# A change to a kernel

A Trainium2 kernel in raw Bass. Each change is traced through the code before it is run; then its result is given, and at the end why.

## The inputs

From the reference program:

~~~python
D_MODEL = 1024
BATCH = 1
SEQ = 512
DEPTH = 1
POOL_WIDTH = D_MODEL // 2
POOL_WINDOWS = (2, 4, 8, 16)
N_POOL_GROUPS = len(POOL_WINDOWS)
POOL_GROUP = POOL_WIDTH // N_POOL_GROUPS
N_HEADS = 8
HEAD_DIM = 64
ATTN_WIDTH = N_HEADS * HEAD_DIM
MOBA_BLOCK = 256
MOBA_TOPK = 3
Q_CHUNK = 32
D_FF = 4 * D_MODEL
N_BRANCHES = 2
IN_WIDTH = POOL_WIDTH + 3 * ATTN_WIDTH + N_BRANCHES * D_MODEL
EPS = 1e-6
NEG = -1e30
DEPTH_2 = 2
N_MIXERS = 2
N_DIFF_LAYERS = (DEPTH_2 + 1) // 2
N_SWA_LAYERS = DEPTH_2 // 2
DIFF_HEADS = 8
DIFF_HEAD_DIM = D_MODEL // DIFF_HEADS // 2
DIFF_Q_BLOCK = 128
SWA_Q_HEADS = 16
SWA_KV_HEADS = 4
SWA_GROUP = SWA_Q_HEADS // SWA_KV_HEADS
SWA_HEAD_DIM = D_MODEL // SWA_Q_HEADS
WINDOW = 128
SWA_BLOCK = WINDOW
ROPE_DIM = 64
ROPE_THETA = 10000.0
D_FF_2 = 2816
CONV_WIDTH = 3
PLE_DIM = 256
_drawn_inputs = setup_inputs
def setup_inputs(seed=0):
    out = dict(first_inputs(seed))
    for name, value in second_inputs(seed + 1).items():
        if name != "x":
            out[name + "_2"] = value
    return out
def setup_inputs(seed=0):
    import zlib
    import numpy as np
    out = dict(_drawn_inputs(seed))
    spreads = {}
    factors = {'norm_mix_pre': 3.202,
     'b_gate': 25.634,
     'pool_scale': 11.615,
     'norm_mix_post': 11.205,
     'norm_mlp_pre': 17.527,
     'norm_mlp_post': 13.638,
     'ple_norm_2': 52.101,
     'diff_lambda_2': 5.525,
     'diff_subln_2': 9.155,
     'swa_sinks_2': 29.904,
     'ffn_conv_b_2': 14.106,
     'attn_norm_2': 2.691,
     'ffn_norm_2': 5.331}
    for name, (base, spread) in spreads.items():
        noise = np.random.default_rng([zlib.crc32(name.encode()), seed]).standard_normal(out[name].shape)
        drawn = base * np.exp(spread * noise) if base else spread * noise
        out[name] = __import__('jax').numpy.asarray(drawn.astype(out[name].dtype))
    for name, factor in factors.items():
        out[name] = (out[name] * factor).astype(out[name].dtype)
    return out
~~~

## The kernel

This version passes the check below. Parts that the changes do not touch are left out, as marked.

~~~python
from contextlib import ExitStack
import numpy as np
import concourse.bass as bass
from concourse import mybir
F = mybir.dt.float32
R = mybir.dt.float32r
I32 = mybir.dt.int32
ACT = mybir.ActivationFunctionType
ALU = mybir.AluOpType
AX = mybir.AxisListType.X
S = 512
NC = 8
EPS = 1e-6
BIG = 3.0e38
NU = 6
LOOK = 4
NP = 3
NT = 5
AHEAD = 0.4
MARGIN = 0.2
LATER = (1.5, 4.0)
FF2 = 22
V_COLS = {}
def vec_layout():
    at = 0
    for name, n in (("mix_pre", 8), ("b_gate", 16), ("pool_scale", 4), ("mix_post", 8), ("mlp_pre", 8),
                    ("mlp_post", 8), ("attn", 16), ("ffn", 16), ("ple", 16), ("final", 8), ("subln", 1),
                    ("cw", 264), ("cb", 88), ("sinks", 16), ("invf", 1), ("sgn", 1), ("qs", 4),
                    ("icnt", 64)):
        V_COLS[name] = at
        at += n
    return at
NV = vec_layout()
class Signal:
    def __init__(self, name):
        self.name, self.sem, self.n, self.at = name, None, 0, {}
    def mark(self, key, by=1):
        self.n += by
        self.at[key] = self.n
        return self.sem, by
class Lane:
    def __init__(self, e):
        self.e, self.seen = e, {}
    def wait_ge(self, signal, key):
        value = 0 if isinstance(self.e, Count) else signal.at[key]
        if self.seen.get(signal.name, 0) < value:
            self.seen[signal.name] = value
            self.e.wait_ge(signal.sem, value)
class Count:
    def wait_ge(self, *a, **k):
        return self
# ... lines 52 to 55 left out
    def __init__(self, views):
        self.views, self.free = dict(enumerate(views)), [(i, ()) for i in range(len(views))]
    def get(self):
        assert self.free, "no buffer is free"
        i, events = self.free.pop(0)
        return i, self.views[i], tuple(events)
    def release(self, i, *events):
        self.free.append((i, events))
    def lend(self, views, *events):
        for v in views:
            i = len(self.views)
            self.views[i] = v
            self.free.append((i, events))
    def take_back(self, first):
        gone = [x for x in self.free if x[0] >= first]
        self.free = [x for x in self.free if x[0] < first]
        assert len(gone) == len(self.views) - first
        for i, _ in gone:
            del self.views[i]
        return tuple(t for _, ts in gone for t in ts)
def program(nc, A, out):
    with ExitStack() as ctx:
# ... lines 78 to 80 left out
        for s in m.signals.values():
            s.sem = ctx.enter_context(nc.semaphore(s.name))
# ... lines 83 to 92 left out
class Machine:
    def __init__(self, nc, ctx):
        def sb(name, shape, dt):
            return ctx.enter_context(nc.sbuf_tensor(name, shape, dt))
        self.ra = sb("ra", [128, 32, 2, S], R)
        self.h = sb("h", [128, NC, S], F)
        self.raw = sb("raw", [128, NP, 2, S], F)
        self.fa = sb("fa", [128, 8, S], F)
# ... lines 101 to 107 left out
        self.vec = sb("vec", [128, NV], F)
# ... lines 109 to 113 left out
        self.banks = [ctx.enter_context(nc.psum_tensor(f"b{i}", [128, S], F)) for i in range(8)]
        self.parked = nc.dram_tensor("parked", (2, 128, NC, S), F, kind="Internal").ap()
# ... lines 116 to 119 left out
    def sig(self, name):
        return self.signals.setdefault(name, Signal(name))
    def hl(self, i):
        return self.ra[:, i, 0, :], self.ra[:, i, 1, :]
    def vc(self, name, i):
        return self.vec[:, V_COLS[name] + i:V_COLS[name] + i + 1]
STB = 7
SWAP = [(i + 16) % 32 for i in range(32)]
TWO_PI = 2 * np.pi
MAGIC = 1.5 * 2.0 ** 23
def piece(x, bits=12):
    m, ex = np.frexp(x)
    return float(np.ldexp(np.round(m * 2.0 ** bits), int(ex) - bits))
# ... lines 133 to 137 left out
    for n, (kind, a) in enumerate(table):
# ... lines 139 to 157 left out
            w.wait_ge(*a)
def gpsimd_program(e, m, table):
    w = Lane(e)
    w_high, w_low, low, els = (m.sig(k) for k in ("w_high", "w_low_p", "low_p", "elem_p"))
    for n, (kind, a) in enumerate(table):
        if kind == "constants":
            e.memset(m.ident[:, :], 0.0).then_inc(*els.mark((n, 0)))
            e.memset(m.ones[:, :], 1.0).then_inc(*els.mark((n, 1)))
            w.wait_ge(els, (n, 0))
            e.affine_select(out=m.ident[:, :], in_=m.ident[:, :], compare_op=ALU.not_equal, fill=1.0, base=0,
                            pattern=[[-1, 128]], channel_multiplier=1).then_inc(*els.mark(n))
        elif kind == "split":
            src, (wh, wl), landed, unit_used = a
            w.wait_ge(*landed)
            w.wait_ge(w_high, n)
            e.tensor_tensor(wl, src, wh.bitcast(F), ALU.subtract).then_inc(*w_low.mark(n))
        elif kind == "rest" and a[4] == "p":
            dl, dh, src, rounded = a[:4]
            w.wait_ge(*rounded)
            e.tensor_tensor(dl, src, dh.bitcast(F), ALU.subtract).then_inc(*low.mark(n))
        elif kind == "sum_square" and a[3] == "p":
            q, squared, sum_ready = a[:3]
            w.wait_ge(*squared)
            w.wait_ge(*sum_ready)
            e.tensor_tensor(m.ssq[:, :], m.ssq[:, :], q, ALU.add).then_inc(*els.mark(n))
        elif kind == "rope" and a[6] == "p":
            sh, t1, sr = a[0], a[1], a[5]
            w.wait_ge(m.sig("rope_v"), (n, 0))
            w.wait_ge(*a[9])
            e.tensor_tensor(sh, sh, sr, ALU.mult).then_inc(*els.mark((n, 0)))
            w.wait_ge(m.sig("rope_v"), (n, 1))
            w.wait_ge(els, (n, 0))
            e.tensor_tensor(t1, t1, sh, ALU.add).then_inc(*els.mark(n))
        elif kind == "silu":
            z, y, conv = a
            w.wait_ge(m.sig("act"), n)
            e.tensor_tensor(y, y, z, ALU.mult).then_inc(*els.mark(n))
        elif kind == "normalize" and a[2] == "p":
            p, su, _, inverse = a
            w.wait_ge(*inverse)
            e.tensor_scalar(p, p, su, 1.0, ALU.mult, ALU.mult).then_inc(*els.mark(n))
def scalar_program(e, m, table):
    w = Lane(e)
    w_high, high, square, act, soft = (m.sig(k) for k in ("w_high", "high", "square", "act", "soft_a"))
    for n, (kind, a) in enumerate(table):
        if kind == "warm":
            w.wait_ge(*a[0])
            e.activation(m.sm[:, 94:95], m.ones[:, 0:1], ACT.Copy).then_inc(*act.mark(n))
        elif kind == "split":
            src, (wh, wl), landed, unit_used = a
            w.wait_ge(*landed)
            if unit_used is not None:
                w.wait_ge(*unit_used)
            e.activation(wh, src, ACT.Copy).then_inc(*w_high.mark(n))
        elif kind == "round":
            dst, src, made, free, scale = a
            for t in made + free:
                w.wait_ge(*t)
            if scale != 1.0:
                e.activation(src, src, ACT.Copy, scale=scale).then_inc(*high.mark((n, 0)))
                w.wait_ge(high, (n, 0))
            e.activation(dst, src, ACT.Copy).then_inc(*high.mark(n))
        elif kind == "input_high":
            uh, src, g, made, free = a
            for t in made + free:
                w.wait_ge(*t)
            e.activation(uh, src, ACT.Copy, scale=g).then_inc(*high.mark(n))
        elif kind == "square_first":
            src, made, sum_free = a
            for t in made + sum_free:
                w.wait_ge(*t)
            e.activation(m.ssq[:, :], src, ACT.Square).then_inc(*square.mark(n))
        elif kind == "copy_rb":
            spread_done, free = a
            w.wait_ge(*spread_done)
            for t in free:
                w.wait_ge(*t)
            e.activation(m.rb[:, :], m.banks[STB][:, :], ACT.Copy).then_inc(*act.mark(n))
        elif kind == "sine":
            dst, r, reduced, which = a
            w.wait_ge(*reduced)
            e.activation(dst, r, ACT.Sin).then_inc(*act.mark(n))
        elif kind == "exp_diff":
            for c, (b, dst, nm, su, max_done, free) in enumerate(a):
                w.wait_ge(*max_done)
                for t in free:
                    w.wait_ge(*t)
                e.activation(dst, m.banks[b][:, :], ACT.Exp, bias=nm,
                             accum_out=su).then_inc(*soft.mark((n, c)))
        elif kind == "exp":
            p, nm, su, min_done = a
# ... lines 249 to 260 left out
        elif kind == "sigmoid":
            z, bias, made = a
            w.wait_ge(*made)
            if bias is None:
                e.activation(z, z, ACT.Sigmoid).then_inc(*act.mark(n))
            else:
                e.activation(z, z, ACT.Sigmoid, bias=bias).then_inc(*act.mark(n))
        elif kind == "copy_out":
            dst, b, made, free = a
            w.wait_ge(*made)
            for t in free:
                w.wait_ge(*t)
            e.activation(dst, m.banks[b][:, :], ACT.Copy).then_inc(*act.mark(n))
        elif kind == "square_relu":
            z, made = a
            w.wait_ge(*made)
            e.activation(z, z, ACT.Square).then_inc(*act.mark(n))
        elif kind == "lambda":
            z, landed = a
            w.wait_ge(m.sig("stat_v"), (n, 1))
            e.activation(z[:, 386:388], z[:, 384:386], ACT.Exp).then_inc(*act.mark(n))
        elif kind == "square_of":
            q, z, z_done, free = a
            w.wait_ge(*z_done)
            for t in free:
                w.wait_ge(*t)
            e.activation(q, z, ACT.Square).then_inc(*square.mark(n))
        elif kind == "conv_one":
            y, z, mid, cb, z_done, free = a
            w.wait_ge(*z_done)
            for t in free:
                w.wait_ge(*t)
            e.activation(y, z, ACT.Identity, scale=mid, bias=cb).then_inc(*act.mark(n))
        elif kind == "silu":
            z, y, conv = a
            w.wait_ge(*conv)
            e.activation(z, y, ACT.Sigmoid).then_inc(*act.mark(n))
def tensor_program(e, m, table):
    w = Lane(e)
    mm, score, turned, pv, stat = (m.sig(k) for k in ("mm", "score", "turned", "pv", "stat_t"))
    for n, (kind, a) in enumerate(table):
        if kind == "mm":
# ... lines 303 to 309 left out
            for j, (b, c) in enumerate(places):
# ... lines 311 to 314 left out
                if stop or j == len(places) - 1:
                    last.then_inc(*mm.mark((n, j)))
        elif kind == "hold" and a[0] == "pe":
            for t in a[1]:
                w.wait_ge(*t)
# ... lines 320 to 378 left out
def vector_program(e, m, table):
# ... lines 380 to 382 left out
    for n, (kind, a) in enumerate(table):
        if kind == "hold" and a[0] == "dve":
            for t in a[1]:
                w.wait_ge(*t)
# ... lines 387 to 431 left out
        elif kind == "angles":
# ... lines 433 to 460 left out
            else:
                x = e.tensor_scalar(r, r, 3.1415925, -3.1415925, ALU.min, ALU.max)
            x.then_inc(*rope.mark(n))
        elif kind == "sine":
            dst, r, reduced, which = a
            if which:
                w.wait_ge(m.sig("act"), n)
                e.tensor_scalar(dst, dst, m.vc("sgn", 0), None, ALU.mult).then_inc(*rope.mark(n))
        elif kind == "row_max":
# ... lines 470 to 513 left out
        elif kind in ("turn_low", "out_low"):
# ... lines 515 to 603 left out
        elif kind == "lambda":
            z, landed = a
            w.wait_ge(*landed)
            L = z[:, 0:256].rearrange("p (a b c) -> p a b c", a=2, b=2)
# ... lines 608 to 610 left out
            e.reduce_sum(z[:, 384:386], z[:, 256:384].rearrange("p (a b) -> p a b", b=64),
                         AX).then_inc(*stat.mark((n, 1)))
            w.wait_ge(m.sig("act"), n)
            e.tensor_tensor(m.lam, z[:, 387:388], z[:, 386:387], ALU.subtract).then_inc(*stat.mark((n, 2)))
            w.wait_ge(stat, (n, 2))
# ... lines 616 to 672 left out
def piece_time(n):
    return 0.16 + 0.53 * n / S
PSUM_READS = ("scaled_out", "scaled_q", "relu", "gated", "accumulate", "residual", "out_copy", "out_scale", "final",
# ... lines 676 to 689 left out
    if kind in ("row_max", "mask_min", "exp", "normalize", "turn_high", "turn_low", "combine"):
# ... lines 691 to 695 left out
    if kind in ("reciprocal", "sum_ratio", "sink_column", "eps_sums"):
# ... lines 697 to 699 left out
    if kind in ("rope", "residual_norm", "fold_rope", "lambda"):
# ... lines 701 to 706 left out
class Schedule:
    def __init__(self, m, A, out, units):
        self.m, self.plan, self.units, self.rows = m, units, [], []
        self.last = {}
        self.clock = dict(pe=0.0, ve=0.0, ac=0.0, gp=0.0)
        self.begun, self.ended = [], {}
        build(self, m, A, out)
    def row(self, kind, *args):
        self.rows.append((kind, args))
        self.begun.append(self.time_of(args))
        return len(self.rows) - 1
    def time_of(self, events):
        if isinstance(events, tuple):
            if len(events) == 2 and isinstance(events[0], Signal):
                name, key = events[0].name, events[1]
                if (name, key) in self.ended:
                    return self.ended[(name, key)]
                return self.begun[key[0] if isinstance(key, tuple) else key]
            return max([self.time_of(x) for x in events], default=0.0)
        return 0.0
    def done(self, engine, name, key):
        n = key[0] if isinstance(key, tuple) else key
        kind, args = self.rows[n]
        start = max(self.clock[engine], self.begun[n] + 0.06)
        took = duration(kind, engine, args)
        self.begun[n] = self.ended[(name, key)] = start + took
        self.clock[engine] = start + max(0.06, took - (0.0 if engine in ("pe", "gp") else 0.09))
        self.last[engine] = (self.m.sig(name), key)
        return self.last[engine]
    def now(self, engine):
        return (self.last[engine],) if engine in self.last else ()
class Flow:
    def __init__(self, sc):
        self.sc, self.products, self.waiting = sc, None, []
    def add(self, process):
        step = next(process, None)
        if step is not None:
            self.waiting.append((*step, process))
    def resume(self, entry):
        self.waiting.remove(entry)
        self.add(entry[3])
    def run(self, products):
        self.products = products
        sc, more = self.sc, True
        while self.waiting or more:
            ripe = []
            for entry in self.waiting:
                events = entry[2]()
                if events is not None:
                    ripe.append((sc.time_of(tuple(events)), entry))
            now = sc.clock["pe"]
            side = [x for x in ripe if x[1][1] != "pe" and x[0] <= now + AHEAD]
            if side:
# ... lines 760 to 766 left out
            if more:
                step = next(self.products, "end")
                if step == "end":
                    more = False
                    continue
                if step != "idle" or len(self.waiting) != before:
                    continue
            assert ripe, "no step can be taken"
            self.resume(min(ripe, key=lambda x: x[0])[1])
def build(sc, m, A, out):
    h, fa, sm, banks, vec, hl, vc = m.h, m.fa, m.sm, m.banks, m.vec, m.hl, m.vc
    row, done, now, plan = sc.row, sc.done, sc.now, sc.plan
    rope, cr, sr = m.rope, m.cr, m.sr
    U_A = [hl(i) for i in range(8)]
    U_B = [hl(24 + i) for i in range(8)]
    U = list(U_A)
    WS = [hl(8 + i) for i in range(NU)]
# ... lines 784 to 791 left out
    def put_weights(k):
        slot = k % NP
        name, i = plan[k]
        sig = m.sig(f"raw{slot}")
        landed_of[k] = (sig, row("weights", slot, A[name][i], slot_split[slot], sig))
    def put_split(u):
        k = u // 2
        slot = k % NP
        n = row("split", m.raw[:, slot, u % 2, :], WS[u % NU], landed_of[k], unit_used.get(u - NU))
        done("ac", "w_high", n)
        unit_tok[u] = done("gp", "w_low_p", n)
        if u % 2:
            slot_split[slot] = unit_tok[u]
            if k + NP < len(plan):
                put_weights(k + NP)
    def next_unit(name, idx):
        u = st["used"]
        st["used"] += 1
        if u % 2 == 0:
            sc.units.append((name, idx // 2))
        if plan is None:
            return u, WS[u % NU], None
        assert plan[u // 2] == (name, idx // 2), (plan[u // 2], name, idx)
        while st["split"] < min(total, u + 1 + min(LOOK, 1 + u)):
            put_split(st["split"])
            st["split"] += 1
        return u, WS[u % NU], unit_tok[u]
    flow = Flow(sc)
    launch = flow.add
    def rot(l):
        b = l.pop(0)
        l.append(b)
        return b
    def banks_of(lb, n):
        if None in [bank_free[b] for b in lb[:n]]:
            return None
        bs = [rot(lb) for _ in range(n)]
        freed = tuple(t for b in bs for t in bank_free[b])
        for b in bs:
            bank_free[b] = None
        return bs, freed
    def multiply(unit, places, x, freed, start, stop, evac=None):
        u, parts, split_done = unit
        xh, xl, xt = x
        n = row("mm", parts, split_done, (xh, xl), tuple(xt), places, freed, start, stop)
        unit_used[u] = done("pe", "mm", (n, len(places) - 1))
        if stop:
            for j, (b, _) in enumerate(places):
                evac(j, b, (m.sig("mm"), (n, j)))
    def linear(name, G, K, rhs, ntiles, evac, lb, first=0):
        kk = 4 // G
        base = first * K // 4
        for g in range(ntiles // G):
            got = banks_of(lb, G)
            while got is None:
                yield "idle"
                got = banks_of(lb, G)
            bs, freed = got
            for ku in range(K // kk):
                unit = next_unit(name, base + g * (K // kk) + ku)
                for q in range(kk):
                    k = ku * kk + q
                    while rhs(k) is None:
                        yield "idle"
                    places = tuple((b, (q * G + j) * 128) for j, b in enumerate(bs))
                    multiply(unit, places, rhs(k), freed, k == 0, k == K - 1,
# ... lines 858 to 860 left out
    def linear_pairs(name, rhs, ntiles, evac, lb):
        for j in range(ntiles):
            if j % 2 == 0:
                unit = next_unit(name, j // 2)
            got = banks_of(lb, 1)
            while got is None:
                yield "idle"
                got = banks_of(lb, 1)
            (b,), freed = got
            for k in range(2):
                while rhs(k) is None:
                    yield "idle"
                multiply(unit, ((b, (2 * k + j % 2) * 128),), rhs(k), freed, k == 0, k == 1,
                         lambda _, b, t: evac(j, b, t))
                freed = ()
                yield
    T = Pool([m.tmp[:, i, :] for i in range(NT)])
    T.lend([m.gbuf[:, i, :] for i in range(4)])
    def take_back(first):
        gone, n = [], len(T.views) - first
        while True:
            gone += [x for x in T.free if x[0] >= first]
            T.free = [x for x in T.free if x[0] < first]
            if len(gone) == n:
                break
            yield "idle"
        for i, _ in gone:
            del T.views[i]
        return tuple(t for _, ts in gone for t in ts)
    def parts_of(dst, src, made, eng, free, tell, scale=1.0):
        dh, dl = dst
        yield 0, "ac", lambda: (*made, *free())
        hi = done("ac", "high", row("round", dh, src, tuple(made), tuple(free()), scale))
        yield 0, eng, lambda: (hi,)
        n = row("rest", dl, dh, src, hi, eng)
        tell(done("ve", "low_v", n) if eng == "v" else done("gp", "low_p", n))
    stat = dict(sum_free=(), rb_use=(), cols={})
    def rstd_cols(parts, D, col, eps=None):
        n = row("columns", tuple(parts), bank_free[STB], D, col, stat["cols"].get(col, ()), eps)
        done("pe", "stat_t", n)
        bank_free[STB] = ((m.sig("stat_v"), (n, 0)),)
        stat["cols"][col] = (done("ve", "stat_v", n),)
        return stat["cols"][col][0]
    def spread(col, rooted):
        n = row("spread", col, rooted, bank_free[STB])
        bank_free[STB] = None
        return done("pe", "stat_t", n)
    def norm(slots, sums=None, rank=-3, keep=False, two=False):
        return dict(slots=slots, tok=[None] * NC, n=0, sum=None, rb=None, spread=None, last=False, sums=sums, rank=rank, keep=keep, two=two)
    def rhs_of(x):
        return lambda k: (*x["slots"][k], x["tok"][k]) if x["tok"][k] else None
    def square(x, src, made, then=None):
        yield 0, "ac", lambda: (made,) if x["n"] == 0 or (x["sum"] and T.free) else None
        x["n"] += 1
        if x["n"] == 1:
            x["sum"] = done("ac", "square", row("square_first", src, (made,), stat["sum_free"]))
            x["left"] = NC - 1
            if then:
                then(x["sum"])
            return
        i, q, free = T.get()
        s = done("ac", "square", row("square_of", q, src, made, free))
        if then:
            then(s)
        if x["left"] == 1 and x["two"]:
            launch(root(x, (i, q, s)))
            return
        yield 0, "v", lambda: (s, x["sum"])
        eng = "v" if x["left"] == 1 else x["sums"] or ("p" if sc.clock["gp"] + 0.5 < sc.clock["ve"] else "v")
        n = row("sum_square", q, s, x["sum"], eng)
        x["sum"] = done("ve", "elem_v", n) if eng == "v" else done("gp", "elem_p", n)
        T.release(i, x["sum"])
        x["left"] -= 1
        if x["left"] == 0:
            launch(root(x))
    def root(x, more=None):
        made = (x["sum"], more[2]) if more else (x["sum"],)
        yield x["rank"], "pe", lambda: None if bank_free[STB] is None else (*made, *bank_free[STB])
        v = rstd_cols(((m.ssq, x["sum"]), *([more[1:]] if more else [])), 1024.0, 0)
        stat["sum_free"] = now("pe")
        if more:
            T.release(more[0], *now("pe"))
        yield x["rank"], "pe", lambda: None if bank_free[STB] is None else (v, *bank_free[STB])
        x["spread"] = t = spread(0, v)
        if x["last"]:
            return
        if x["keep"]:
            x["rb"] = t
            return
        yield 0, "ac", lambda: (t, *stat["rb_use"])
        x["rb"] = done("ac", "act", row("copy_rb", t, stat["rb_use"]))
        bank_free[STB] = (x["rb"],)
    def scaled(x, b, tok, need=3):
        yield 0, "v", lambda: (tok, x["rb"]) if x["rb"] and len(T.free) >= need else None
        i, z, free = T.get()
        v = done("ve", "evac", row("scaled_out", z, b, x["rb"], free, tok))
        bank_free[b] = stat["rb_use"] = (v,)
        return i, z, v
    nin = [0]
    def load(dst, src, *before, after=None):
        sig = m.sig(f"in{nin[0]}")
        nin[0] += 1
        n = row("load", sig, dst, src, before)
        sc.begun[n] += 3.0 if after is None else after
        return (sig, n)
    h_tok = [(load(h[:, 0, :], A["x"][:, 0, :], after=0.0),)]
    t_vec = load(vec[:, :], A["vec"], after=0.0)
    for i, (a, b) in enumerate(((1, 2), (2, 4), (4, 6), (6, 8))):
        if plan and i < NP:
            put_weights(i)
        h_tok += [(load(h[:, a:b, :], A["x"][:, a:b, :], after=(1.0, 3.0, 6.0, 7.5)[i]),)] * (b - a)
    t_cst = load(m.mask[:, 0:S], A["alibi"])
    n = row("constants")
    row("warm", (m.sig("elem_p"), (n, 1)))
    t_id = done("gp", "elem_p", n)
    row("hold", "pe", (t_id,))
    row("hold", "dve", (t_id,))
    row("hold", "act", (t_vec,))
    row("hold", "dve", (t_vec,))
    def make_u(x, k, gain, free):
        uh, ul = x["slots"][k]
        g = vc(*gain)
        yield 0, "ac", lambda: (*h_tok[k], *free)
        rounded = done("ac", "high", row("input_high", uh, h[:, k, :], g, h_tok[k], tuple(free)))
        yield 0, "v", lambda: (rounded,)
        n = row("input_low", (uh, ul), h[:, k, :], g, rounded, h_tok[k], tuple(free))
        x["tok"][k] = (done("ve", "low_v", n),)
    def input_of(x, k, gain, free):
        launch(make_u(x, k, (gain[0], gain[1] + k), free))
        launch(square(x, h[:, k, :], h_tok[k][0]))
    t_rope = []
    def rope_table(which, shift, add):
        yield 0, "v", lambda: () if len(T.free) > 6 else None
        (i0, ang, f0), (i1, n1, f1), (i2, nh, f2), (i3, r, f3) = (T.get() for _ in range(4))
        v = load(ang.bitcast(I32), A["pos"], *f0)
        before = (*f1, *f2, *f3)
        for step in range(16):
            yield 5, "v", lambda: (v,)
            v = done("ve", "rope_v", row("angles", step, (ang, n1, nh, r), (shift, add), (*before, v)))
            before = ()
        yield 0, "ac", lambda: (v,)
        n = row("sine", rope[:, which, :], r, v, which)
        v = done("ac", "act", n)
        if which:
            v = done("ve", "rope_v", n)
        for i in (i0, i1, i2, i3):
            T.release(i, v)
        t_rope.append(v)
    LB2 = [0, 1]
# ... lines 1010 to 1013 left out
    def outputs(name, part, ready, scores_done, evac, early):
        def add(j, b, tok):
            h_tok[j] = bank_free[b] = (done("ve", "evac", row("residual", h[:, j, :], banks[b][:, :], (tok,), h_tok[j])),)
        if early:
            for z, stage in enumerate("ab"):
                while not ready(2 * z + 1):
                    yield "idle"
                yield from linear_pairs(name + stage, lambda k: part(2 * z + k), 8, add, LB2)
        else:
            while not ready(3):
                yield "idle"
            yield from linear(name + "a", 1, 4, part, 8, add, LB2)
        while not ready(5) or not scores_done():
            yield "idle"
        yield from linear_pairs(name + "c", lambda k: part(4 + k), 8, add, [0, 1, 2, 3])
        while not ready(6):
            yield "idle"
        yield from linear_pairs(name + "d", lambda k: part(6 + k) if ready(6 + k) else None, 8, evac,
                                [0, 1, 2, 3, 4, 5, 6, STB])
# ... lines 1033 to 1038 left out
        def lows(t, i, b, nb, k0, turned):
            h0 = 128 * (i % 2)
            dst = [pt[i // 2][z][:, k0:k0 + nb, h0:h0 + 128] for z in range(2)]
            src = banks[b][:, 0:128 * nb].rearrange("p (a b) -> p a b", b=128)
            free = (used[(t - 1, i // 2)],) if t and i % 2 == 0 else ()
            yield 0, "ac", lambda: (turned, *free)
            hi = done("ac", "high", row("turn_high", dst[0], src, turned, free))
            yield 0, "ve", lambda: (hi,)
            lo = done("ve", "low_v", row("turn_low", dst[1], dst[0], src, hi))
            bank_free[b] = (lo,)
            small[(t, i)] = lo
        def turns_of(t):
            for i in range(4):
                def need():
                    if (t, i) not in p_done or bank_free[tbk[0]] is None or (t and (t - 1, i // 2) not in used):
                        return None
                    return (p_done[(t, i)], *bank_free[tbk[0]])
# ... lines 1056 to 1067 left out
                def need():
                    if (t, 2 * pr) not in small or (t, 2 * pr + 1) not in small or VT(t) is None:
                        return None
                    if pr == 0 and bank_free[obk] is None:
                        return None
                    return (*VT(t)[2], small[(t, 2 * pr)], small[(t, 2 * pr + 1)], *(bank_free[obk] or ()))
# ... lines 1074 to 1092 left out
    def attention_pairs(npairs, Q, KT, VT, span, c0, sinks, mask_of, slope, O, PTb, norm_on):
        PB = Pool([fa[:, i, :] for i in range(8)])
# ... lines 1095 to 1120 left out
                def need():
                    if len(PB.free) < 2 or None in (bank_free[sbk[0]], bank_free[sbk[1]]):
                        return None
                    if Q(2 * p) is None or KT(2 * p) is None:
                        return None
                    return (*bank_free[sbk[0]], *bank_free[sbk[1]], *Q(2 * p)[3], *KT(2 * p)[3])
# ... lines 1127 to 1147 left out
        def P_of(t, i, freed=None):
            x = tile[(t, i)]
            if freed:
                PB.release(x["k"], freed)
            return x["p"]
        launch(scores(0))
        heads(2 * npairs, VT, span, O, PTb, P_of, p_done, lambda t: 8 * (t // 2) + 6 + 4 * (t % 2), 1)
    def attention_diff(n, Q, KT, VT, span, O, PTb):
        PB = Pool([fa[:, i, :] for i in range(8)])
# ... lines 1157 to 1183 left out
                def need():
                    if not PB.free or not T.free or None in (bank_free[sbk[0]], bank_free[sbk[1]]):
                        return None
                    if Q(t) is None or KT(t) is None:
                        return None
                    return (*bank_free[sbk[0]], *bank_free[sbk[1]], *Q(t)[3], *KT(t)[3])
# ... lines 1190 to 1208 left out
        def P_of(t, i, freed=None):
            x = tile[(t, i)]
            if freed:
                PB.release(x["k"], freed)
            return x["p"]
# ... lines 1214 to 1233 left out
    def fold(x, before):
        yield 0, "v", lambda: (x["rb"], *t_rope) if x["rb"] and len(t_rope) == 2 else None
        t_cr[0] = done("ve", "rope_v", row("fold_rope", x["rb"], (*t_rope, *before)))
        stat["rb_use"] = (t_cr[0],)
# ... lines 1238 to 1247 left out
            def tell(y):
                T.release(j, y)
                qk_tok[key] = (y,)
# ... lines 1251 to 1253 left out
    def O1(t, pv_done):
        j, r = t // 2, 64 * (t % 2)
        oh, ol = (z[r:r + 64, :] for z in hl(OO + j))
        src = banks[obk][r:r + 64, :]
        yield 0, "ac", lambda: (pv_done,)
        hi = done("ac", "high", row("out_high", oh, src, pv_done))
        yield 0, "ve", lambda: (hi,)
        lo = done("ve", "low_v", row("out_low", ol, oh, src, hi))
        bank_free[obk] = (lo,)
        o_tok[j] = o_tok.get(j, ()) + (lo,)
    def y_chunk(j):
        return fa[:, j, :]
    y_tok = {}
    def a_slot(blk, q):
        return X0 + (blk % 2) * 4 + q
    a_tok = {}
    a_free = {}
    def rhs_a(blk):
        return lambda k: (*hl(a_slot(blk, k)), a_tok[(blk, k)]) if (blk, k) in a_tok else None
    def small_consts():
        yield 0, "v", lambda: () if len(T.free) > 4 else None
        i, z, free = T.get()
        n = row("lambda", z, load(z[:, 0:256], A["lam"], *free))
        done("ac", "act", n)
        T.release(i, done("ve", "stat_v", n))
    pts, parked = {}, {}
    def layer_input(l, k, free):
        yield 0, "ac", lambda: () if len(T.free) > 4 else None
        i, z, f = T.get()
        t_p = load(z, A["p"][l][:, k, :], *f)
        def tell(y):
            T.release(i, y)
            pts[(l, k)] = (y,)
        yield from parts_of(hl(24 + k), z, (t_p,), "v", lambda: free, tell)
    def park(l):
        def f(j, b, tok):
            def process():
                yield 0, "ac", lambda: (tok,) if len(T.free) > 2 else None
                i, z, free = T.get()
                c = done("ac", "act", row("copy_out", z, b, tok, free))
                bank_free[b] = (c,)
                sig = m.sig(f"parked{l}{j}")
                n = row("park", m.parked[l][:, j, :], z, c, sig)
                sc.begun[n] += 3.0
                parked[(l, j)] = (sig, n)
                T.release(i, (sig, n))
            launch(process())
        return f
    def layer_projection(l, lb):
        rp = lambda k: (*hl(24 + k), pts[(l, k)]) if (l, k) in pts else None
        yield from linear_pairs(f"p_p{l}", rp, 8, park(l), lb)
    OO = X0 + 6
    def first_block():
        nonlocal OO
        QK, VV, OO, PY, PT1 = X0, X0 + 4, X0 + 6, X0 + 10, X0 + 14
        u = norm(U_A, "v", -2)
        for k in range(NC):
            input_of(u, k, ("mix_pre", 0), ())
        rhs_u = rhs_of(u)
        p_in = {}
        def qk_tile(j, which, gain):
            def process(b, tok):
                gate = lambda: j < 2 or j - 2 in scored
                if gain is None:
                    i, z, v = yield from scaled(u, b, tok, 5)
                else:
                    yield 0, "v", lambda: (tok, u["rb"]) if u["rb"] and len(T.free) >= 5 else None
                    i, z, free = T.get()
                    v = done("ve", "evac", row("scaled_q", z, b, gain, u["rb"], free, tok))
                    bank_free[b] = stat["rb_use"] = (v,)
                yield 0, "ac", lambda: (v,) if gate() else None
                def tell(y):
                    T.release(i, y)
                    qk_tok[("qk"[which], j)] = (y,)
                yield from parts_of(hl(QK + (j % 2) * 2 + which), z, (v,), "p", lambda: now("pe"), tell)
            return lambda _, b, tok: launch(process(b, tok))
        def pool_in(g):
            def process(b, tok):
                i0, x, v = yield from scaled(u, b, tok, 5)
                yield 0, "v", lambda: (v,) if len(T.free) > 3 else None
                (i1, y1, f1), (i2, y2, f2) = T.get(), T.get()
                src, dst, oth, free = x, y1, y2, (*f1, *f2)
                for r in range(g + 1):
                    yield 0, "v", lambda: (v,)
                    v = done("ve", "elem_v", row("double", dst, src, 1 << r, v, free))
                    src, dst, oth, free = dst, oth, dst, ()
                yield 0, "v", lambda: (v,)
                v = done("ve", "elem_v", row("mean", dst, src, x, g, v))
                def tell(y):
                    for i in (i0, i1, i2):
                        T.release(i, y)
                    p_in[g] = (y,)
                yield from parts_of(hl(PY + g), dst, (v,), "p", tuple, tell)
            return lambda _, b, tok: launch(process(b, tok))
        qs = lambda j: vc("qs", j)
        def Q1(t):
            j = t // 2
            return (*hl(QK + (j % 2) * 2), 64 * (t % 2), qk_tok[("q", j)]) if ("q", j) in qk_tok else None
        def K1(t):
            j = t // 2
            return (*hl(QK + (j % 2) * 2 + 1), 64 * (t % 2), qk_tok[("k", j)]) if ("k", j) in qk_tok else None
        def V1(t):
            j = t // 2
            return (*hl(VV + j % 2), qk_tok[("v", j)]) if ("v", j) in qk_tok else None
# ... lines 1358 to 1372 left out
        def pool_weights():
            yield 0, "ac", lambda: () if len(T.free) > 2 and 7 in heads_used else None
            i, raw, free = T.get()
            t = load(raw, A["pool_w"], *free)
            def tell(y):
                T.release(i, y)
                pw_tok.append(y)
            yield from parts_of(pw_parts, raw, (t,), "v", lambda: now("pe"), tell)
# ... lines 1381 to 1392 left out
            def tell(y):
                T.release(i, y)
                pool_done[g] = (y,)
            yield from parts_of(hl(PY + g), z, (v,), "v", lambda: (t,), tell)
        MM = [QK + i for i in range(6)] + [PT1, PT1 + 1]
        m_tok = {}
        sg = {}
        def evac_g(base):
            def f(j, b, tok):
                def process():
                    i, z, v = yield from scaled(u, b, tok, 4)
                    yield 0, "ac", lambda: (v,)
                    sg[(base, j)] = (i, z, done("ac", "act", row("sigmoid", z, vc("b_gate", base + j), v)))
                launch(process())
            return f
        def evac_bp(j, b, tok):
            def process():
                yield 0, "v", lambda: (tok, sg[(0, j)][2]) if (0, j) in sg else None
                i, z, g = sg[(0, j)]
                v = done("ve", "evac", row("gated", z, b, tok, g))
                sg[(1, j)] = (i, z, v)
                bank_free[b] = (v,)
            launch(process())
        def evac_ba(j, b, tok):
            def process():
                yield 0, "v", lambda: (tok, sg[(8, j)][2], sg[(1, j)][2]) if (8, j) in sg and (1, j) in sg else None
                i, z, g = sg[(8, j)]
                i0, z0, v0 = sg[(1, j)]
                v = done("ve", "evac", row("gated", z, b, tok, g))
                bank_free[b] = (v,)
                w = done("ve", "elem_v", row("merge", z, z0, v, v0))
                T.release(i0, w)
                def tell(y):
                    T.release(i, y)
                    m_tok[j] = (y,)
                yield from parts_of(hl(MM[j]), z, (w,), "v", lambda: t_heads, tell)
# ... lines 1429 to 1435 left out
        yield from linear("w_ga", 2, 8, rhs_u, 2, evac_g(8), LB2, first=0)
        while 7 not in heads_used:
            yield "idle"
        t_heads = now("pe")
        for jj in range(4):
# ... lines 1441 to 1448 left out
        def post_norm(gain, nxt, u_free, spare):
            yn = norm(None, rank=-2, keep=True, two=True)
            u = norm(U_A, rank=-2 if nxt[0] == "attn" else -3)
            def parts(k, b, made):
                uh, ul = u["slots"][k]
                ps, g = banks[b][:, :], vc(nxt[0], nxt[1] + k)
                yield 0, "ac", lambda: (made,)
                done("ac", "high", row("input_high", uh, ps, g, (made,), u_free))
                h_tok[k] = (done("ac", "act", row("copy_out", h[:, k, :], b, made, ())),)
                launch(square(u, h[:, k, :], h_tok[k][0]))
                yield 0, "v", lambda: h_tok[k]
                n = row("input_low", (uh, ul), ps, g, h_tok[k][0], (made,), u_free)
                u["tok"][k] = (done("ve", "low_v", n),)
                bank_free[b] = (u["tok"][k][0], h_tok[k][0])
            def residual(k):
                yield 0, "v", lambda: (yn["rb"], y_tok[k], *bank_free[spare[0]]) if yn["rb"] and (
                    bank_free[spare[0]] is not None) and (k < 2 or u["tok"][k - 2]) else None
                b = rot(spare)
                v = done("ve", "elem_v", row("residual_norm", b, y_chunk(k), h[:, k, :], vc(gain, k), yn["rb"],
                                             y_tok[k], bank_free[b]))
                bank_free[b] = None
                launch(parts(k, b, v))
                if k + 1 < NC:
                    launch(residual(k + 1))
                else:
                    bank_free[STB] = (v,)
            launch(residual(0))
            return yn, u
        def evac_y(yn):
            def f(j, b, tok):
                def copied(s):
                    y_tok[j] = done("ac", "act", row("copy_out", y_chunk(j), b, tok, t_heads))
                    bank_free[b] = (y_tok[j],)
                launch(square(yn, banks[b][:, :], tok, copied))
            return f
        spare = []
# ... lines 1485 to 1492 left out
        def evac_up(blk):
            def f(j, b, tok):
                q = j - 4 * blk
                def process():
                    if blk == 0:
                        yield 0, "ac", lambda: (tok,) if len(T.free) > 1 else None
                        i, z, free = T.get()
                        c = done("ac", "act", row("copy_out", z, b, tok, free))
                        bank_free[b] = (c,)
                        yield 0, "v", lambda: (c, u2["rb"]) if u2["rb"] else None
# ... lines 1503 to 1509 left out
                    yield 0, "ac", lambda: (v,)
                    s = done("ac", "act", row("square_relu", z, v))
                    def tell(y):
                        T.release(i, y)
                        a_tok[(blk, q)] = (y,)
# ... lines 1515 to 1517 left out
        def evac_acc(first, last, yn):
            def f(j, b, tok):
                if first:
                    y_tok[j] = done("ac", "act", row("copy_out", y_chunk(j), b, tok, h_tok[j]))
                else:
                    y_tok[j] = done("ve", "evac", row("accumulate", y_chunk(j), b, tok, y_tok[j]))
                bank_free[b] = (y_tok[j],)
                if last:
                    launch(square(yn, y_chunk(j), y_tok[j]))
            return f
        a_free[-2] = a_free[-1] = now("pe")
        NB = 8
# ... lines 1530 to 1547 left out
    def residual_to(nxt, u, free):
        def f(j, b, tok):
            v = done("ve", "evac", row("residual", h[:, j, :], banks[b][:, :], (tok,), h_tok[j]))
            h_tok[j] = bank_free[b] = (v,)
            input_of(u, j, nxt, free)
        return f
    sum1_tok, sum1_free = {}, {}
    def sum1(t, i):
        c = 56 + 4 * (t % 2) + i
        return sm[:, c:c + 1]
    def second_block_diff(u):
# ... lines 1559 to 1563 left out
        def O2(t, pv_done):
# ... lines 1565 to 1569 left out
            j, q, f2 = T.get()
            sq = done("ac", "square", row("square_of", q, z, z_t, f2))
            c = 56 + 4 * (t % 2)
            eps = done("ve", "soft_v", row("eps_sums", sm[:, 64:68], sm[:, c:c + 4], sum1_tok[t]))
# ... lines 1574 to 1582 left out
            def tell(y):
                T.release(i, y)
                o_tok2[t] = (y,)
# ... lines 1586 to 1609 left out
    def ffn2(l, u, slots, nxt_gain):
# ... lines 1611 to 1615 left out
        def fetch():
            yield 0, "ac", lambda: heads_end
            for j in range(0, NC, 2):
                pl[j] = pl[j + 1] = load(fa[:, j:j + 2, :], m.parked[l][:, j:j + 2, :], *heads_end, parked[(l, j)],
                                         parked[(l, j + 1)])
        def slot_of(b, q):
            return X0 + 8 + q if b == 5 else a_slot(b, q)
        def rhs_a(b):
            return lambda k: (*hl(slot_of(b, k)), a_tok[(b, k)]) if (b, k) in a_tok else None
# ... lines 1625 to 1641 left out
                        def tell(w):
                            T.release(iy, w)
                            a_tok[(b, q)] = (w,)
# ... lines 1645 to 1660 left out
        def up(b):
            G, off = (4, 4 * b) if b < 5 else (2, 20)
            sfx, fst = ("", 4 * b) if b < 5 else ("t", 0)
            for val in (False, True):
                ev = evac_conv(b, val)
                yield from linear(f"f_{'gv'[val]}{l}{sfx}", G, 8, rhs_u, G, lambda j, bk, t: ev(j - fst + off, bk, t),
                                  LB7, first=fst)
        def add_h(j, bk, tok):
            h_tok[j] = bank_free[bk] = (done("ve", "evac", row("residual", h[:, j, :], banks[bk][:, :], (tok,), h_tok[j])),)
        def down(b):
            yield from linear(f"f_d{l}", 1, 4, rhs_a(b), 8, lambda j, bk, t: add_h(j - 8 * b, bk, t), LB7, first=8 * b)
            a_free[b] = now("pe")
        def down_last(u_free):
            def evac(j, bk, tok):
                add_h(j, bk, tok)
                input_of(pn, j, ("ple", 8 * l), u_free)
# ... lines 1677 to 1730 left out
    def second_block_sliding(u, crsr_free):
        nonlocal OO
        QK, KK, VV, PT3 = X0, X0 + 2, X0 + 4, X0 + 6
        OO = 0
# ... lines 1735 to 1743 left out
        def sinks(t, b):
            sunk[t] = (done("ve", "soft_v", row("sink_column", b, t, bank_free[b])),)
            bank_free[b] = sunk[t]
        def mask_of(t, i):
            lo = (128, 0, 0, 385)[i]
            return m.mask[:, lo:(385, 385, 385, 642)[i]], (*t_band, *sunk[t])
        def kv_of(t):
            return (t // 2) // 4
        def Q3(t):
            j = t // 2
            return (*hl(QK + j % 2), 64 * (t % 2), qk_tok[("q3", j)]) if ("q3", j) in qk_tok else None
        def K3(t):
            g = kv_of(t)
            return (*hl(KK + g), 64 * (t % 2), qk_tok[("k3", g)]) if ("k3", g) in qk_tok else None
        def V3(t):
            g = kv_of(t)
            return (*hl(VV + g), qk_tok[("v3", g)]) if ("v3", g) in qk_tok else None
# ... lines 1761 to 1776 left out
    def last_norm(x):
        stored = m.sig("stored")
        def process():
            yield 0, "v", lambda: (x["spread"],) if x["spread"] else None
            for k in range(NC):
                v = done("ve", "elem_v", row("final", k, x["spread"], h_tok[k]))
                if k % 2:
                    n = row("store", out[:, k - 1:k + 1, :], h[:, k - 1:k + 1, :], v, stored)
            row("stored", stored, n)
        launch(process())
    def whole():
        u = yield from first_block()
        u = yield from second_block_diff(u)
        u, back = yield from ffn2(0, u, U_B, ("attn", 8))
        u = yield from second_block_sliding(u, back)
        x, _ = yield from ffn2(1, u, None, None)
        last_norm(x)
    flow.run(whole())
    assert plan is None or st["used"] == total
def lay(w, G):
    K, N = w.shape
    kk = 4 // G
    u = w.reshape(K // 128 // kk, kk, 128, N // (128 * G), 128 * G).transpose(3, 0, 2, 1, 4).reshape(-1, 2, 128, 512)
    return np.ascontiguousarray(u.transpose(0, 2, 1, 3)).reshape(-1, 128, 1024)
def lay_blocks(w, n, G):
    return np.concatenate([lay(w[i:i + n], G) for i in range(0, w.shape[0], n)])
def lay_outputs(a, name, w, early):
    for z, stage in enumerate("abcd"):
        a[name + stage] = lay(w[256 * z:256 * z + 256], 2)
    if not early:
        a[name + "a"] = lay(w[:512], 1)
        del a[name + "b"]
def half_interleave(w):
    K, N = w.shape
    return w.reshape(K, N // 64, 2, 2, 16).transpose(0, 1, 3, 2, 4).reshape(K, N)
SWA_ORDER = [4 * (2 * (j // 4) + r) + j % 4 for j in range(8) for r in range(2)]
def columns(v):
    v = v.reshape(-1, v.shape[-1])
    return np.concatenate([r.reshape(-1, 128).T for r in v], axis=1)
# ... lines 1816 to 1882 left out
def kernel(**inputs):
    import concourse.bacc as bacc
    from concourse.bass_utils import run_bass_kernel_spmd
    nc = bacc.Bacc("TRN2", target_bir_lowering=False, num_devices=1)
    arrays = {f"in_{k}": v for k, v in layout(inputs).items()}
    aps = {k[3:]: nc.dram_tensor(k, v.shape, mybir.dt.from_np(v.dtype), kind="ExternalInput").ap()
           for k, v in arrays.items()}
    out = nc.dram_tensor("out_dram", (128, 8, 512), F, kind="ExternalOutput").ap()
    program(nc, aps, out)
    r = run_bass_kernel_spmd(nc, [arrays], core_ids=[0])
    got = r.results[0]["out_dram"]
    return np.ascontiguousarray(got.transpose(1, 0, 2).reshape(1024, 512).T)[None]
~~~

## The check

Each version is built for the chip and then run in the instruction-level simulator with its race detector on. The run must end, and the outputs must be finite and agree with the reference within bounds. A version can fail by a data race, a semaphore race, a deadlock, NaN or inf, wrong values, a read of memory that it has not written, or a refusal by the build. The simulator fills memory that was never written with NaN and refuses most reads of bytes that still belong to an earlier tile.

## Change 1, to the kernel above

~~~diff
--- before.py
+++ after.py
@@ -961,7 +961,7 @@
         sig = m.sig(f"in{nin[0]}")
         nin[0] += 1
         n = row("load", sig, dst, src, before)
-        sc.begun[n] += 3.0 if after is None else after
+        sc.begun[n] = max(sc.begun[n], sc.clock["pe"]) + 3.5 if after is None else after
         return (sig, n)
     h_tok = [(load(h[:, 0, :], A["x"][:, 0, :], after=0.0),)]
     t_vec = load(vec[:, :], A["vec"], after=0.0)
@@ -1307,7 +1307,11 @@
         nonlocal OO
         QK, VV, OO, PY, PT1 = X0, X0 + 4, X0 + 6, X0 + 10, X0 + 14
         u = norm(U_A, "v", -2)
-        for k in range(NC):
+        launch(make_u(u, 0, ("mix_pre", 0), ()))
+        while u["tok"][0] is None:
+            yield "idle"
+        launch(square(u, h[:, 0, :], h_tok[0][0]))
+        for k in range(1, NC):
             input_of(u, k, ("mix_pre", 0), ())
         rhs_u = rhs_of(u)
         p_in = {}
~~~

### Trace

1. Hunks in order.
 - `load`: `sc.begun[n]` changes from an addition to `max(sc.begun[n], sc.clock["pe"]) + 3.5 if after is None else after`. It touches the builder's time estimate only. No buffer, bank, semaphore or operand is named.
 - `first_block`: the k = 0 process `make_u` is launched alone, the generator yields "idle" until `u["tok"][0]` is set, then `square` for k = 0 is launched, and `input_of` covers k = 1..7. It touches `h[:, 0, :]`, `U_A[0]`, `ssq`, and the row order on ACT and VectorE.

2. Precedence in hunk 1. The conditional binds last, so the value is `(max(...) + 3.5)` or `after`. For the explicit loads (0.0, 0.0, 1.0, 3.0, 6.0, 7.5), `before` is `()`. Then `time_of((sig, dst, src, ()))` has four members, each giving 0.0, so `begun` was 0.0 and assignment equals addition. The `alibi` load moves from 3.0 to 3.5. `sc.clock` holds "pe" from `__init__`, set before `build`. There is no missing name.

3. Does `begun` reach an emitted instruction? It is read in `time_of`, in `done` for `start`, and through `ripe` in `Flow.run`. Emission takes the row table, and each wait takes `signal.at[key]`. So the estimate selects the order of rows and some engine choices, such as `sc.clock["gp"] + 0.5 < sc.clock["ve"]` in `square`. Norm `u` carries `sums="v"`, so its sums stay on VectorE. Waits are rows' own events, whichever order is chosen.

4. Arguments of the direct launch. `input_of(u, 0, ("mix_pre", 0), ())` called `make_u(x, k, (gain[0], gain[1] + k), free)`, which is `("mix_pre", 0)` at k = 0, identical to the new call. `square(u, h[:, 0, :], h_tok[0][0])` also matches. Index 0 is skipped by `range(1, NC)`, so no tile is made twice or left out. For k = 1 and k = 7 the gains are columns 1 and 7, as before.

5. Can the idle loop stall the builder? First trip: `waiting` is empty, `next(self.products)` enters `first_block`, and `launch` puts `make_u` at its first yield. Its events lambda gives `(*h_tok[0], *free)`, a one-event tuple, never None. So it is ripe, and its time is 0.0, as PE time is. Either the `side` branch (partly left out) or `self.resume(min(ripe, ...)[1])` takes it. The row `input_high` is added and `make_u` yields `(rounded,)`, again never None. The next resume adds `input_low` and sets `x["tok"][0]`. The following `next` leaves the while. If `waiting` is empty then, `more` is still True and the products are asked before `assert ripe`. The idle loop ends.

6. Does k = 0 have its data? `input_high` waits `made + free`, which is `h_tok[0]`, the load's semaphore, before reading `h[:, 0, :]`. The gain column comes from `vec`, whose wait is `row("hold", "act", (t_vec,))` and `row("hold", "dve", (t_vec,))`, both earlier rows. The Trainium skill states that a DMA's data is landed only at the full count of 16; the load is a whole event with its own `in{n}` signal, so the number of signals is unchanged.

7. Could the later `square` break the sum? Whichever `square` resumes first meets `x["n"] == 0` and issues `square_first`, writing `ssq`. Others need `x["sum"] and T.free`. `left` starts at 7, and seven later squares each subtract one, so `root` launches once. If k = 1 became first, the sum is of the same eight terms. Each `sum_square` waits on `squared` and `sum_ready`, so `ssq` has a chained writer.

8. Does the new ACT order lose a wait? `input_high` 0 now precedes every square. It writes `U_A[0]` high and reads `h`; `square_first` reads `h` and writes `ssq`. The two share only a read. The GpSimd or VectorE consumers wait by event. Nothing was removed with the rearranged lines.

9. Does another order strand the nine temporaries? A later estimate can delay `rope_table` (it takes four when more than six are free), `small_consts` (one when more than four) and `pool_weights`. Once loaded, their steps need no further buffer: `angles` yields `(v,)`, then the sine, then release. So they cannot hold buffers while waiting for buffers. Reuse passes each buffer's release events as `free`, and loads receive them as `before`. Bodies of attention and `ffn2` are partly left out; their printed `need` guards depend on state, not on time.

10. Runtime cycles: every wait names an event of an already added row or of a step in its own row, which the change does not alter, and engines walk the same table, so no wait points to a later row for any chosen order. The weight plan follows `next_unit`, called in the fixed sequence of the products generator; `assert plan[u // 2] == (name, idx // 2)` sees the same names.

11. Weighing. No new access, operand or semaphore appears; only order and timing estimates move. The riskiest access is the earlier read of `h[:, 0, :]` and `vec` by `input_high`, closed by `for t in made + free` and the `hold` on `t_vec`. The remaining doubt is a latent ordering in left-out attention or feed-forward lines that a new row order exposes. The forecast is a pass.

Verdict before the run: it passes the check (chance of passing: 87 in 100).

### Result

The version failed with a data race.

~~~text
RaceCondition: Single-core race (core 0)
READ(vec) without proper synchronization with prior op WRITE(vec) that updates in1 to 16, but this READ only waited on in1 >= 0. The prior op is SDMA packets on HWDGE queue of SP (qSPDynamicHW) engines 0,1,2,3,4,5,6,7,8,9,10,11,12,13,14,15 (#1 on engine 0).
Prior Instruction I-53 :  SP DMACopy out=[dt.float32@vec_set:[[547, 128], [1, 547]]] in=[dt.float32@in_vec_set:[[547, 128], [1, 547]]] queue=qSPDynamicHW mode=Copy oob_is_err=True cce_op=AluOpType.bypass single_packet=False ant_dge_precooked=True  update:S[in1]+=16
Current Instruction I-2827 : ACT Activation wait:S[in0]>=16 out=[dt.float32r@ra_set:[[32768, 128], [1, 512]]] in=[dt.float32@h_set:[[4096, 128], [1, 512]], 0, dt.float32@vec_set:[[547, 128], [1, 1]], 0] func=ActivationFunctionType.Copy  update:S[high]++1
~~~

## Trying a fix

The ACT Activation reading h and vec and writing ra is k = 0's `input_high`. It waits only S[in0]>=16, on x; vec's SP load I-53 raises in1 to 16, and ACT had waited on in1 only to 0. Step 6 trusted `row("hold", "act", (t_vec,))`, but a row waits only where an engine program handles it. The tensor and vector programs handle "pe" and "dve"; the printed scalar branches have no "hold", and lines 249 to 260 likely hold none. Earlier, other waits likely covered ACT's first vec read; the change's lone `make_u` launch puts `input_high` 0 before every square. ACT needs a wait that covers the vec load, such as one on in1, before any vec read. Handling the hold also serves `sigmoid` and `conv_one` biases and scales, which a wait in `input_high` alone would leave implicit. No printed GpSimd or PE branch reads vec.

~~~diff
--- before.py
+++ after.py
@@ -218,4 +218,7 @@
                 w.wait_ge(high, (n, 0))
             e.activation(dst, src, ACT.Copy).then_inc(*high.mark(n))
+        elif kind == "hold" and a[0] == "act":
+            for t in a[1]:
+                w.wait_ge(*t)
         elif kind == "input_high":
             uh, src, g, made, free = a
~~~

The hold row precedes every `input_high` row, so ACT now waits in1>=16 before its first read of vec, and all later ACT reads follow in program order. The vec load has an empty `before`, so the added wait should close no cycle, and row order, buffers and counts stay as they were. The remaining risk is a second ordering fault in left-out lines, exposed by the new row order and hidden behind this first message. A pass is likely. Chance of passing: 88 in 100.

The patched version passed the check.

The pass confirms that handling the ACT hold supplies the wait on `vec`. It also bears out the tries' guess that lines 249 to 260 hold no such branch. It does not show which wait protected the read before the change; the patched version was not run on a chip. The patch cures the fault and keeps both hunks. It holds back no ACT work on `h` that the change could have begun sooner: k = 0's `input_high` comes before every square and needs `vec` itself.

## Why change 1 failed

A row orders nothing until the engine's program turns it into a wait.

In the passing kernel `first_block` launched its processes and ran on to its first yield. `linear` calls `next_unit` before `while rhs(k) is None`, so `put_split` first adds two ACT `split` rows that wait on `raw0` (inferred; lines between are left out). That load is put after `t_vec`. The idle loop yields before any `linear`, so those splits no longer come first.

The Trainium skill's DMA page says a semaphore increment lands only after every earlier write from that SDMA engine. A 16-engine `raw0` load therefore covers `vec`, likely what protected the pair. The load of `h[:, 0, :]` is put before `vec` and covers nothing of it. A chip could read unlanded gains too, because nothing orders the pair.

The trace in hindsight. Step 6 is wrong. It took the hold row for the wait on the gain column without looking for the branch that consumes it. The printed `scalar_program` starts at `if kind == "warm":` and shows none. Twelve of its lines are left out, so the wait needed an open question rather than a closure; the patched version's pass fits their holding none.

Step 11 rests its pass on the same row. Step 3's "Waits are rows' own events, whichever order is chosen" fails here, since the `vec` read had no event in its own row. Step 8 noticed that `input_high` 0 moved forward on ACT, but compared it only with squares. It missed the `split` rows that `next_unit` adds, whose `raw0` wait likely no longer came before it. Its "Nothing was removed" looked at lines, not at the waits that preceded the read on that engine.

To carry over. When a change moves an instruction earlier on its engine, match each operand to a wait that this engine's program really emits. For a row such as `hold`, find the branch that consumes it, and list the earlier waits that the new order no longer puts in front.
